# A change to a kernel

A Trainium2 kernel in raw Bass. Each change is traced through the code before it is run; then its result is given, and at the end why.

## The inputs

From the reference program:

~~~python
D_MODEL = 1024
BATCH = 1
SEQ = 256
DEPTH = 1
MLA_HEADS = 8
MLA_NOPE_DIM = 64
MLA_ROPE_DIM = 32
MLA_QK_DIM = MLA_NOPE_DIM + MLA_ROPE_DIM
MLA_V_DIM = 64
MLA_Q_LORA = 256
MLA_KV_LORA = 128
MLA_WIDTH = MLA_HEADS * MLA_V_DIM
MOBA_HEADS = 8
MOBA_HEAD_DIM = 64
MOBA_BLOCK = 256
MOBA_TOPK = 3
MOBA_WIDTH = MOBA_HEADS * MOBA_HEAD_DIM
MIX_WIDTH = MLA_WIDTH + MOBA_WIDTH
IN_SPLITS = [
    MLA_Q_LORA,
    MLA_Q_LORA + MLA_KV_LORA,
    MLA_Q_LORA + MLA_KV_LORA + MLA_ROPE_DIM,
    MLA_Q_LORA + MLA_KV_LORA + MLA_ROPE_DIM + MOBA_WIDTH,
    MLA_Q_LORA + MLA_KV_LORA + MLA_ROPE_DIM + 2 * MOBA_WIDTH,
]
IN_WIDTH = MLA_Q_LORA + MLA_KV_LORA + MLA_ROPE_DIM + 3 * MOBA_WIDTH
ROPE_THETA = 10000.0
NORM_EPS = 1e-6
ATTN_Q_BLOCK = 128
MOBA_Q_CHUNK = 16
N_GROUPS = 4
EXPERTS_PER_GROUP = 8
N_EXPERTS = N_GROUPS * EXPERTS_PER_GROUP
EXPERT_TOPK = 2
EXPERT_HIDDEN = 256
MOE_ROW_BLOCK = 256
kernel_name = 'hymba_style_mla_moba_hiermoe_block'
def setup_inputs(seed: int = 0) -> dict:
    key = jax.random.key(seed)
    ks = jax.random.split(key, 32)
    f32 = jnp.float32
    L = DEPTH
    def dense(k, shape, fan_in):
        return jax.random.normal(k, shape, f32) * fan_in ** -0.5
    def gain(k, n):
        return 1.0 + 0.02 * jax.random.normal(k, (L, n), f32)
    return {
        'x': jax.random.normal(ks[0], (BATCH, SEQ, D_MODEL), f32),
        'attn_norm_g': gain(ks[1], D_MODEL),
        'w_in': dense(ks[2], (L, D_MODEL, IN_WIDTH), D_MODEL),
        'mla_q_lat_g': gain(ks[3], MLA_Q_LORA),
        'w_q_up': dense(ks[4], (L, MLA_Q_LORA, MLA_HEADS * MLA_QK_DIM), MLA_Q_LORA),
        'mla_kv_lat_g': gain(ks[5], MLA_KV_LORA),
        'w_kv_up': dense(ks[6], (L, MLA_KV_LORA, MLA_HEADS * (MLA_NOPE_DIM + MLA_V_DIM)), MLA_KV_LORA),
        'mla_q_head_g': gain(ks[7], MLA_QK_DIM),
        'mla_k_head_g': gain(ks[8], MLA_QK_DIM),
        'moba_q_head_g': gain(ks[9], MOBA_HEAD_DIM),
        'moba_k_head_g': gain(ks[10], MOBA_HEAD_DIM),
        'out_norm_mla_g': gain(ks[11], MLA_WIDTH),
        'out_norm_moba_g': gain(ks[12], MOBA_WIDTH),
        'w_out': dense(ks[13], (L, MIX_WIDTH, D_MODEL), MIX_WIDTH),
        'ffn_norm_g': gain(ks[14], D_MODEL),
        'w_router_group': dense(ks[15], (L, D_MODEL, N_GROUPS), D_MODEL),
        'b_router_group': 0.01 * jax.random.normal(ks[16], (L, N_GROUPS), f32),
        'w_router_expert': dense(ks[17], (L, D_MODEL, N_EXPERTS), D_MODEL),
        'b_router_expert': 0.01 * jax.random.normal(ks[18], (L, N_EXPERTS), f32),
        'w_gate': dense(ks[19], (L, N_EXPERTS, D_MODEL, EXPERT_HIDDEN), D_MODEL),
        'w_up': dense(ks[20], (L, N_EXPERTS, D_MODEL, EXPERT_HIDDEN), D_MODEL),
        'w_down': dense(ks[21], (L, N_EXPERTS, EXPERT_HIDDEN, D_MODEL), EXPERT_HIDDEN),
    }
def setup_inputs(seed=0):
    import zlib
    import numpy as np
    out = dict(_drawn_inputs(seed))
    spreads = {}
    factors = {'mla_q_lat_g': 4.153,
     'mla_q_head_g': 4.225,
     'mla_k_head_g': 3.032,
     'moba_q_head_g': 4.926,
     'moba_k_head_g': 3.533,
     'out_norm_mla_g': 3.508,
     'out_norm_moba_g': 3.921,
     'ffn_norm_g': 2.683,
     'b_router_group': 8.0,
     'b_router_expert': 5.717}
    for name, (base, spread) in spreads.items():
        noise = np.random.default_rng([zlib.crc32(name.encode()), seed]).standard_normal(out[name].shape)
        drawn = base * np.exp(spread * noise) if base else spread * noise
        out[name] = jnp.asarray(drawn.astype(out[name].dtype))
    for name, factor in factors.items():
        out[name] = (out[name] * factor).astype(out[name].dtype)
    return out
~~~

## The kernel

This version passes the check below. Parts that the changes do not touch are left out, as marked.

~~~python
from contextlib import ExitStack
import numpy as np
import concourse.bass as bass
from concourse import mybir
P = 128
S = 256
NT = S // P
D = 1024
KT = D // P
H = 8
NOPE, RD, QK = 64, 32, 96
DH = 64
QL, KVL = 256, 128
IN_W = QL + KVL + RD + 3 * H * DH
C0 = QL + KVL + RD
NG, EPG = 4, 8
NE = NG * EPG
HID = 256
C = 32
EB = P // C
NB = NE // EB
OVC = S // C - 1
OVB = 2 * S // C // EB
OFF = 1000.0
EPS = 1e-6
NEG = -1.0e30
SLOT = 3 * KT * HID
KEY = S
# ... lines 29 to 31 left out
ALU = mybir.AluOpType
ACT = mybir.ActivationFunctionType
AX = mybir.AxisListType
CI, CM, CR, CS = 0, 128, 256, 384
CONST_W = CS + C
ROPE_W = 2 * DH + 2 * RD
def shape_constants():
# ... lines 39 to 43 left out
    c[:, CS:CS + C] = np.tile(np.eye(C), (P // C, 1))
# ... lines 45 to 51 left out
def layer(nc, a, out):
    with ExitStack() as ctx:
        def sb(name, shape, dt=F32):
            return ctx.enter_context(nc.sbuf_tensor(name, shape, dt))
        def sem(name):
            return ctx.enter_context(nc.semaphore(name))
        ring = sb("ring", [P, EB * SLOT])
        w_in = ring[:, EB * SLOT - KT * IN_W:EB * SLOT].rearrange("p (k n) -> p k n", k=KT)
# ... lines 60 to 64 left out
        actT = sb("actT", [P, KT, S])
        hn = actT[:, :, :].rearrange("p k n -> p (k n)").rearrange("p (t k n) -> p t k n", t=NT, k=KT)
        const = sb("const", [P, CONST_W])
        ident = const[:, CI:CI + P]
        rope = sb("rope", [P, NT, ROPE_W])
        zone = sb("zone", [P, 2 * H * QK + 2 * H * QK + H * P + NT * C0 + NT * H * DH + NT * H * P + 2 * H * DH])
        z0 = 0
        def in_zone(n):
            nonlocal z0
            z0 += n
            return zone[:, z0 - n:z0]
# ... lines 76 to 84 left out
        mq = sb("mq", [P, NT, H * DH])
# ... lines 86 to 105 left out
        gf = sb("gf", [P, KT])
        go = sb("go", [P, KT])
        gql = sb("gql", [P, 2])
        gkvl = sb("gkvl", [P, 1])
        g_row = sb("g_row", [P, 2 * QK + 2 * DH])
        b_row = sb("b_row", [P, NG + NE])
# ... lines 112 to 117 left out
        eps = sb("eps", [P, 1])
        ones = sb("ones", [P, P])
        st = sb("st", [P, 160])
# ... lines 121 to 124 left out
        rt = mq[:, :, :].rearrange("p t n -> p (t n)")
# ... lines 126 to 133 left out
        W = NE * OVC
# ... lines 135 to 140 left out
        def scratch_of(lo, n):
            return rt[:, lo:lo + NT * n].rearrange("p (t n) -> p t n", t=NT)
# ... lines 143 to 156 left out
        assert z0 <= zone.shape[1]
        zeros = y_sb[:, 0:256].bitcast(BF16)
        ov = mk_flat[:, 616:616 + 3 * P]
        there, place = [rt[:, 384 + n * W:384 + (n + 1) * W] for n in range(2)]
        scratch = ka_flat[:, 3 * W + OVB * P:4 * W + OVB * P]
        B = [ctx.enter_context(nc.psum_tensor(f"bank{i}", [P, 512], F32)) for i in range(8)]
        names = """const_in gains_in wup_in wout_in wr_in setup pool_const tables
            gx_in x_rt rx_ready xT_done actT_ready proj_done raw_ready lat_rt latn_ready latT_done latT_ready
            lift_done raw2_ready mv_ready sq_done red_done rt_done swap_done heads_ready headT_done headT_act headT_dve
            score_done max_ready exp_done pT_done pT_even pT_odd pv_done o_ready o_rt oT_done mixT_ready
            outp_done x1b_ready x1_ready x1_rt hT_done h2T_ready logit_done hn_ready lg_ready r_exp r_max rank_in rank_done
            key_ready keybc_done keybc_ready hot_ready gath_done xg_ready up_done u_ready fold_done sil_ready g_ready
            down_done y_dve y_act back_ready scat_done weight_ready nb_ready ovk_ready ovt_done ov_ready y_out
# ... lines 170 to 183 left out
        def ms_h(u):
            return st_h[:, 16 * u:16 * u + 8]
        def r_h(u):
            return st_h[:, 16 * u + 8:16 * u + 16]
        UNITS = [("mq", 0), ("mk", 0), ("mq", 1), ("mk", 1), ("qa", 0), ("ka", 0), ("qa", 1), ("ka", 1)]
        RAW = {("mq", 0): 3, ("mq", 1): 4, ("mk", 0): 5, ("mk", 1): 6}
        RAW2 = {("qa", 0): 2, ("ka", 0): 4, ("qa", 1): 6, ("ka", 1): 8}
        def wait_raw(eng, unit):
            if unit in RAW:
                eng.wait_ge(s["raw_ready"], RAW[unit])
            else:
                eng.wait_ge(s["raw2_ready"], RAW2[unit])
        class Steps:
            def __init__(self, eng, name):
                self.eng, self.sem, self.n = eng, s[name], 0
            def __call__(self, ins):
                self.n += 1
                ins.then_inc(self.sem, 1)
                self.eng.wait_ge(self.sem, self.n)
        def load_expert(eng, i, e):
            base = i * SLOT
            n = KT * HID
            for j, w in enumerate((a["w_gate"], a["w_up"])):
                eng.dma_start(ring[:, base + j * n:base + (j + 1) * n],
                              w[0, e].rearrange("(p k) n -> p (k n)", k=KT)).then_inc(gu_in[i], 16)
        def load_down(eng, i, e):
            base = i * SLOT + 2 * KT * HID
            eng.dma_start(ring[:, base:base + 2 * D].rearrange("p (j n) -> p j n", j=2),
                          a["w_down"][0, e].rearrange("(j p) n -> p j n", j=2)).then_inc(dn_in[i], 16)
        TURNS = [(u, 0) for u in range(4)] + [(u, n) for u in range(4, 8) for n in range(2)]
        def turn_of(n):
            u, half = TURNS[n]
            kind, t = UNITS[u]
            full = {"mq": mqT, "mk": mkT, "qa": qaT, "ka": kaT}[kind]
            w = P if kind[0] == "m" else QK
            return u, half, full[0:w, 4 * half:4 * half + 4, t * P:(t + 1) * P], (6, 2, 7, 3)[n] if n < 4 else 7
        def head_turned(eng, n):
            _, _, dst, bank = turn_of(n)
            eng.wait_ge(s["headT_done"], n + 1)
            copy = eng.tensor_copy if n % 2 else eng.copy
            copy(dst, B[bank][0:dst.shape[0], :].rearrange("p (h s) -> p h s", h=4)).then_inc(s[("headT_act", "headT_dve")[n % 2]], 1)
        def head_pT(eng, h):
            eng.wait_ge(s["pT_done"], h + 1)
            if h >= 3:
                eng.wait_ge(s["pv_done"], h - 2)
            copy = eng.copy if h % 2 else eng.tensor_copy
            copy(pT_sb[:, h % 3, :], B[2 + h % 2][:, 0:3 * P]).then_inc(s[("pT_even", "pT_odd")[h % 2]], 1)
        block = ctx.enter_context(nc.Block())
        @block.sync
        def _(sp):
            sp.dma_start(x_sb[:, 0, :], a["x"][0, 0:P, :]).then_inc(x_in[0], 16)
            sp.dma_start(const[:, :], a["consts"]).then_inc(s["const_in"], 16)
            sp.dma_start(x_sb[:, 1, :], a["x"][0, P:2 * P, :]).then_inc(x_in[1], 16)
            sp.dma_start(gx[:, :], a["attn_norm_g"][0].rearrange("(p k) -> p k", k=KT)).then_inc(s["gx_in"], 16)
            w = a["w_in"][0].rearrange("(p k) n -> p k n", k=KT)
            for k in range(KT):
                sp.dma_start(w_in[:, k, :], w[:, k, :]).then_inc(win_in[k], 16)
            sp.dma_start(wup[:, 0:2 * H * QK], a["w_q_up"][0].rearrange("(p k) n -> p (k n)", k=2)).then_inc(s["wup_in"], 16)
            sp.dma_start(w_kvup, a["w_kv_up"][0]).then_inc(s["wup_in"], 16)
            for g in range(2):
                sp.dma_start(w_out[:, 4 * g:4 * g + 4, :], a["w_out"][0, 512 * g:512 * g + 512, :].rearrange("(p k) n -> p k n", k=4)).then_inc(s["wout_in"], 16)
            sp.wait_ge(s["proj_done"], 8)
            for i in (2, 3):
                load_expert(sp, i, i - 2)
                load_down(sp, i, i - 2)
            sp.wait_ge(s["headT_done"], 4)
            for dst, src in ((w_r[:, :, 0:NG], a["w_router_group"]), (w_r[:, :, NG:], a["w_router_expert"])):
                sp.dma_start(dst, src[0].rearrange("(p k) n -> p k n", k=KT)).then_inc(s["wr_in"], 16)
            sp.wait_ge(s["pv_done"], 2 * H)
            for x in range(2):
                for j, w in enumerate((a["w_gate"], a["w_up"])):
                    sp.dma_start(spares[x][:, j * KT * HID:(j + 1) * KT * HID], w[0, EB + x].rearrange("(p k) n -> p (k n)", k=KT)).then_inc(gu_spare[x], 16)
                sp.dma_start(spare_down[x], a["w_down"][0, EB + x].rearrange("(j p) n -> p j n", j=2)).then_inc(dn_spare[x], 16)
            sp.wait_ge(s["outp_done"], 8)
            for i in (0, 1):
                load_expert(sp, i, i + 2)
                load_down(sp, i, i + 2)
            def reload(i, last, e):
                sp.wait_ge(s["up_done"], last + 1)
                load_expert(sp, i, e)
                sp.wait_ge(s["down_done"], last + 1)
                load_down(sp, i, e)
            for last, (i, e) in enumerate(((2, EB + 2), (3, EB + 3), (0, 2 * EB), (1, 2 * EB + 1))):
                reload(i, last, e)
            with sp.Fori(2, NB - 1) as b:
                for i in (2, 3):
                    reload(i, EB * b - EB + i, EB * b + i)
                for i in (0, 1):
                    reload(i, EB * b + i, EB * b + EB + i)
            for i in (2, 3):
                reload(i, EB * (NB - 2) + i, EB * (NB - 1) + i)
            sp.wait_ge(s["nb_ready"], 1)
            n_ov = sp.value_load(nb_i[0:1, 0:1], min_val=0, max_val=OVB)
            with sp.If(n_ov > 0):
                sp.wait_ge(s["ov_ready"], 1)
                with sp.Fori(0, n_ov) as v:
                    for i in range(EB):
                        e = sp.value_load(eid_i[0:1, bass.ds(EB * v + i, 1)], min_val=0, max_val=NE - 1)
                        sp.wait_ge(s["up_done"], EB * v + EB * NB - EB + i + 1)
                        for j, w in enumerate((a["w_gate"], a["w_up"])):
                            sp.dma_start(ring[:, i * SLOT + j * KT * HID:i * SLOT + (j + 1) * KT * HID],
                                         w[0].rearrange("e (p k) n -> p e (k n)", k=KT)[:, bass.ds(e, 1), :]).then_inc(gu_in[i], 16)
                        sp.wait_ge(s["down_done"], EB * v + EB * NB - EB + i + 1)
                        sp.dma_start(down_w[i], a["w_down"][0].rearrange("e (j p) n -> p (e j) n", j=2)[:, bass.ds(2 * e, 2), :]).then_inc(dn_in[i], 16)
            for t in range(NT):
                for hf in range(2):
                    sp.wait_ge(s["y_out"], 2 * t + hf + 1)
                    sp.dma_start(out[0, t * P:(t + 1) * P, 512 * hf:512 * hf + 512], staged[:, t, 512 * hf:512 * hf + 512]).then_inc(s["y_stored"], 16)
            sp.wait_ge(s["y_stored"], 16 * 4)
        @block.gpsimd
        def _(pool):
            step = Steps(pool, "pool_step")
            gains = [(gql[:, :], a["mla_q_lat_g"][0].rearrange("(p k) -> p k", k=2)),
                     (gkvl[:, :], a["mla_kv_lat_g"][0].rearrange("(p k) -> p k", k=1)),
                     (g_row[:, 0:QK], a["mla_q_head_g"].to_broadcast([P, QK])),
                     (g_row[:, QK:2 * QK], a["mla_k_head_g"].to_broadcast([P, QK])),
                     (g_row[:, 2 * QK:2 * QK + DH], a["moba_q_head_g"].to_broadcast([P, DH])),
                     (g_row[:, 2 * QK + DH:], a["moba_k_head_g"].to_broadcast([P, DH])),
                     (go[:, 0:4], a["out_norm_mla_g"][0].rearrange("(p k) -> p k", k=4)),
                     (go[:, 4:8], a["out_norm_moba_g"][0].rearrange("(p k) -> p k", k=4)),
                     (gf[:, :], a["ffn_norm_g"][0].rearrange("(p k) -> p k", k=KT)),
                     (b_row[:, 0:NG], a["b_router_group"].to_broadcast([P, NG])),
                     (b_row[:, NG:], a["b_router_expert"].to_broadcast([P, NE])),
                     (rope[:, :, :], a["rope"].rearrange("(t p) n -> p t n", p=P))]
            for dst, src in gains:
                pool.dma_start(dst, src).then_inc(s["gains_in"], 16)
            pool.wait_ge(s["gains_in"], 16 * 12)
            gq, gk = g_row[:, 0:QK], g_row[:, QK:2 * QK]
            for n, g in enumerate((g_row[:, 2 * QK:2 * QK + DH], g_row[:, 2 * QK + DH:])):
                for t in range(NT):
                    pool.tensor_tensor(tc_m[:, n, t, :], rope[:, t, 0:DH], g, ALU.mult)
                    for h0, h1 in ((0, DH // 2), (DH // 2, 0)):
                        pool.tensor_tensor(ts_m[:, n, t, h0:h0 + DH // 2], rope[:, t, DH + h0:DH + h0 + DH // 2],
# ... lines 317 to 326 left out
            for u, (kind, t) in enumerate(UNITS):
# ... lines 328 to 330 left out
                if kind in ("mq", "mk"):
# ... lines 332 to 338 left out
                    pool.wait_ge(s["sq_done"], u + 1)
                    pool.tensor_tensor(x, x, tc_m[:, n, t, :].unsqueeze(1).to_broadcast([P, H, DH]), ALU.mult).then_inc(s["swap_done"], 1)
                elif kind == "qa":
                    x = qa[:, t, :].rearrange("p (h d) -> p h d", h=H)
# ... lines 343 to 347 left out
                    pool.wait_ge(s["sq_done"], u + 1)
                    pool.tensor_tensor(x, x, tc_a[:, 0, t, :].unsqueeze(1).to_broadcast([P, H, QK]), ALU.mult).then_inc(s["swap_done"], 1)
                else:
                    for h0, h1 in ((0, RD // 2), (RD // 2, 0)):
# ... lines 352 to 355 left out
                    pool.tensor_tensor(ka[:, t, :].rearrange("p (h d) -> p h d", h=H)[:, :, 0:NOPE],
                                       kva[:, t, :].rearrange("p (h d) -> p h d", h=H)[:, :, 0:NOPE],
                                       tc_a[:, 1, t, 0:NOPE].unsqueeze(1).to_broadcast([P, H, NOPE]), ALU.mult).then_inc(s["swap_done"], 1)
            pool.wait_ge(s["headT_done"], len(TURNS))
            pool.iota(slot_row[:, 0:NB, :].rearrange("p b (i c) -> p (b i) c", c=C), [[KEY, NE], [1, C]], base=0,
                      channel_multiplier=0, allow_small_or_imprecise_dtypes=True)
# ... lines 362 to 374 left out
            for i in range(EB):
                ap = ov_pick[:, :, C * i:C * i + C]
                ins = pool.affine_select(out=ap, in_=ap, compare_op=ALU.not_equal, fill=1.0, base=-i,
                                         pattern=[[-EB, OVB], [0, C]], channel_multiplier=1)
            ins.then_inc(s["pool_const"], 1)
        @block.scalar
        def _(act):
            step = Steps(act, "act_step")
            act.wait_ge(s["setup"], 1)
            step(act.activation(st[:, 156:157], eps[:, 0:1], ACT.Sqrt))
            for t in range(NT):
# ... lines 386 to 388 left out
                step(ins)
            act.activation(ms_x, ms_x, ACT.Sqrt, bias=eps[:, 0:1]).then_inc(s["x_rt"], 1)
            act.wait_ge(s["rx_ready"], 1)
            def projected(dst, bank, t):
                return act.activation(dst, bank, ACT.Copy, scale=r_x[:, t:t + 1])
            for t in range(NT):
# ... lines 395 to 399 left out
                step(act.activation(sq[:, t, QL + KVL:C0], lat[:, t, QL + KVL:C0], ACT.Square, scale=QK ** -0.5,
                                    accum_out=ms_pe[:, t:t + 1]))
            act.activation(st_l[:, 0:4], st_l[:, 0:4], ACT.Sqrt, bias=eps[:, 0:1]).then_inc(s["lat_rt"], 1)
            for t in range(NT):
                act.wait_ge(s["proj_done"], 3 + t)
                projected(mq[:, t, :], B[6 + t][:, :], t).then_inc(s["raw_ready"], 1)
            def square(u):
                kind, t = UNITS[u]
                if u >= 2:
                    act.wait_ge(s["red_done"], u - 1)
                d = DH if kind[0] == "m" else QK
                x = {"mq": mq, "mk": mk, "qa": qa, "ka": kva}[kind][:, t, :].rearrange("p (h d) -> p h d", h=H)
                w = NOPE if kind == "ka" else d
                wait_raw(act, (kind, t))
                act.activation(sq[:, u % 2, 0:H * w].rearrange("p (h d) -> p h d", h=H), x[:, :, 0:w], ACT.Square,
                               scale=d ** -0.5).then_inc(s["sq_done"], 1)
            def root(u):
                act.wait_ge(s["red_done"], u + 1)
                act.activation(ms_h(u), ms_h(u), ACT.Sqrt, bias=eps[:, 0:1]).then_inc(s["rt_done"], 1)
            square(0)
            for t in range(NT):
# ... lines 421 to 430 left out
            for n, (dst, bank) in enumerate(lifted):
                act.wait_ge(s["lift_done"], n + 1)
                t, hf = n // 4, n % 2
                w = H * QK // 2 if dst is qa else 512
                act.copy(dst[:, t, hf * w:hf * w + w], B[bank][:, 0:w]).then_inc(s["raw2_ready"], 1)
                if n == 3:
                    square(4)
                    square(5)
                    root(4)
                    root(5)
            square(6)
            square(7)
            root(6)
            root(7)
            for t in range(NT):
                act.wait_ge(s["proj_done"], 7 + t)
                projected(mv[:, t, :], B[4 + t][:, :], t).then_inc(s["mv_ready"], 1)
            step(act.activation(st[:, 156:157], eps[:, 0:1], ACT.Exp))
            head_turned(act, 0)
            head_turned(act, 2)
            def group_squares(g):
                for t in range(NT):
                    act.wait_ge(s["o_ready"], (3 + t, 1 + t)[g])
                    act.activation(junk[:, t, :], xn[:, t, 4 * g:4 * g + 4, :].rearrange("p k n -> p (k n)"),
                                   ACT.Square, scale=512 ** -0.5, accum_out=ms_o[:, t, g:g + 1]).then_inc(s["act_sq"], 1)
            for i in range(2 * H + 3):
# ... lines 457 to 459 left out
                    if i >= 4:
                        act.wait_ge(s["pT_done"], i - 3)
                    for t in range(NT):
                        ins = act.activation(p_sb[:, i % 4, t * P:(2 * t + 1) * P], s_sb[:, i % 3, t * P:(2 * t + 1) * P],
                                             ACT.Exp, bias=nmx[:, i, t:t + 1], scale=scale, accum_out=rsum[:, t, i:i + 1])
                    ins.then_inc(s["exp_done"], 1)
                if i < 8 and i % 2 == 0:
                    head_turned(act, 4 + i)
                if i >= 3 and (i - 3) % 2:
                    head_pT(act, i - 3)
                if i == H + 6:
                    group_squares(1)
            step(act.activation(st[:, 156:157], eps[:, 0:1], ACT.Sqrt))
            group_squares(0)
            act.wait_ge(s["act_sq"], 4)
            act.activation(st_o[:, 0:4], st_o[:, 0:4], ACT.Sqrt, bias=eps[:, 0:1]).then_inc(s["o_rt"], 1)
            for t in range(NT):
                act.wait_ge(s["x1_ready"], 2 * t + 2)
                ins = act.activation(x_sb[:, t, :], xn[:, t, :, :].rearrange("p k n -> p (k n)"), ACT.Square, scale=D ** -0.5,
                                     accum_out=ms_f[:, t:t + 1])
                step(ins)
                act.activation(ms_f[:, t:t + 1], ms_f[:, t:t + 1], ACT.Sqrt, bias=eps[:, 0:1]).then_inc(s["x1_rt"], 1)
            step(act.activation(st[:, 156:157], eps[:, 0:1], ACT.Exp))
            act.wait_ge(s["logit_done"], 2)
# ... lines 484 to 495 left out
            def key_rows():
                for n in range(2):
                    act.wait_ge(s["keybc_done"], n + 1)
                    ins = act.copy(key_bc[:, 2 * n:2 * n + 2, :, :].rearrange("p a t n -> p (a t n)"), B[(7, 4)[n]][:, :])
                ins.then_inc(s["keybc_ready"], 1)
            def outputs_down(b, i, first):
                act.wait_ge(s["down_done"], EB * b + i + 1)
                if i == 0 and not first:
                    act.wait_ge(s["scat_done"], 4 * b)
                for q in (2, 3):
                    ins = act.copy(y_sb[C * i:C * i + C, 256 * q:256 * q + 256], B[7][C * q:C * q + C, 0:256])
                ins.then_inc(s["y_act"], 1)
# ... lines 508 to 531 left out
        def _(pe_):
            pe_.wait_ge(s["const_in"], 16)
            for t in range(NT):
                pe_.wait_ge(x_in[t], 16)
# ... lines 536 to 544 left out
                for c in range(2):
                    for t in range(NT):
                        ins = pe_.matmul(B[4 + 2 * c + t][:, 0:col[c + 1] - col[c]], actT[:, k, t * P:(t + 1) * P],
                                         w_in[:, k, col[c]:col[c + 1]], start=(k == 0), stop=(k == KT - 1))
                        if k == KT - 1:
                            ins.then_inc(s["proj_done"], 1)
            def project(c, banks):
                for t in range(NT):
                    for k in range(KT):
                        ins = pe_.matmul(B[banks[t]][:, :], actT[:, k, t * P:(t + 1) * P],
                                         w_in[:, k, col[c]:col[c + 1]], start=(k == 0), stop=(k == KT - 1))
                    ins.then_inc(s["proj_done"], 1)
            project(2, (0, 1))
            pe_.wait_ge(s["latn_ready"], 1)
            for k in range(2):
                for t in range(NT):
                    ins = pe_.transpose(B[2][:, k * S + t * P:k * S + (t + 1) * P], latn[:, t, k, :], ident)
            ins.then_inc(s["latT_done"], 1)
            for t in range(NT):
                ins = pe_.transpose(B[3][:, t * P:(t + 1) * P], latn[:, t, 2, :], ident)
            ins.then_inc(s["latT_done"], 1)
            pe_.wait_ge(s["latT_ready"], 2)
            pe_.wait_ge(s["wup_in"], 32)
            for t in range(NT):
                pe_.wait_ge(s["raw_ready"], (2, 4)[t])
# ... lines 570 to 574 left out
                if t:
                    pe_.wait_ge(s["raw_ready"], 6)
                for hf in range(2):
                    pe_.matmul(B[(2, 0)[t] + hf][:, :], latT[:, 2, t * P:(t + 1) * P], w_kvup[:, 512 * hf:512 * hf + 512],
                               start=True, stop=True).then_inc(s["lift_done"], 1)
            pe_.wait_ge(s["raw2_ready"], 2)
            project(3, (4, 5))
            def head_turn(n):
                u, half, dst, bank = turn_of(n)
                kind, t = UNITS[u]
                pe_.wait_ge(s["heads_ready"], u + 1)
                if n == 0:
                    pe_.wait_ge(s["raw2_ready"], 8)
                if n >= 5:
                    pe_.wait_ge(s[("headT_dve", "headT_act")[n % 2]], (n + 1) // 2)
                if n == 4:
                    pe_.wait_ge(s["headT_act"], 2)
                src = {"mq": mq, "mk": mk, "qa": qa, "ka": ka}[kind][:, t, :].rearrange("p (h d) -> p h d", d=dst.shape[0])
                for j in range(4):
                    ins = pe_.transpose(B[bank][0:dst.shape[0], j * P:(j + 1) * P], src[:, 4 * half + j, :], ident)
                ins.then_inc(s["headT_done"], 1)
            for n in range(4):
                head_turn(n)
            pe_.wait_ge(s["mv_ready"], 2)
            pe_.wait_ge(s["headT_act"], 2)
            pe_.wait_ge(s["headT_dve"], 2)
            score_bank = (0, 1, 6)
            def scores(h):
                if h >= 3:
                    pe_.wait_ge(s["max_ready"], h - 2)
                if h == H:
                    pe_.wait_ge(s["headT_act"], 6)
                    pe_.wait_ge(s["headT_dve"], 6)
                if h < H:
                    p0 = 64 * (h % 2)
                    q, k = mqT[p0:p0 + DH, h // 2, :], mkT[p0:p0 + DH, h // 2, :]
                else:
                    q, k = qaT[0:QK, h - H, :], kaT[0:QK, h - H, :]
                for t in range(NT):
                    ins = pe_.matmul(B[score_bank[h % 3]][:, t * P:(2 * t + 1) * P], q[:, t * P:(t + 1) * P], k[:, 0:(t + 1) * P], start=True, stop=True)
                ins.then_inc(s["score_done"], 1)
            def turn(h):
                pe_.wait_ge(s["exp_done"], h + 1)
                if h >= 2:
                    pe_.wait_ge(s[("pT_even", "pT_odd")[h % 2]], h // 2)
                for j in range(3):
                    ins = pe_.transpose(B[2 + h % 2][:, j * P:(j + 1) * P], p_sb[:, h % 4, j * P:(j + 1) * P], ident)
                ins.then_inc(s["pT_done"], 1)
            def values(h):
                pe_.wait_ge(s[("pT_even", "pT_odd")[h % 2]], h // 2 + 1)
                g, hh = h // H, h % H
                v = [mv[:, t, DH * hh:DH * hh + DH] if g == 0 else kva[:, t, P * hh + NOPE:P * hh + P] for t in range(NT)]
                if h == H:
                    pe_.wait_ge(s["o_ready"], 1)
                o = [B[((4, 5), (7, 4))[g][t]][:, DH * hh:DH * hh + DH] for t in range(NT)]
                pe_.matmul(o[0], pT_sb[:, h % 3, 0:P], v[0], start=True, stop=True)
                pe_.matmul(o[1], pT_sb[:, h % 3, P:2 * P], v[0], start=True, stop=False)
                pe_.matmul(o[1], pT_sb[:, h % 3, 2 * P:3 * P], v[1], start=False, stop=True).then_inc(s["pv_done"], 1)
            def output_turn(n, bank):
                g, t = 1 - n // 2, n % 2
                for k in range(4):
                    ins = pe_.transpose(B[bank][:, k * P:(k + 1) * P], xn[:, t, 4 * g + k, :], ident)
                ins.then_inc(s["oT_done"], 1)
            for i in range(2 * H + 5):
                if i < 2 * H:
                    scores(i)
                if 3 <= i < 2 * H + 3:
                    turn(i - 3)
                if i >= 5:
                    values(i - 5)
                if i < 8:
                    head_turn(4 + i)
                if i == H + 6:
                    pe_.wait_ge(s["o_ready"], 2)
                    output_turn(0, 5)
                if i == H + 8:
                    pe_.wait_ge(s["mixT_ready"], 1)
                    output_turn(1, 5)
            pe_.wait_ge(s["wout_in"], 32)
            def project_out(g, t, banks):
                for hf in range(2):
                    for k in range(4 * g, 4 * g + 4):
                        ins = pe_.matmul(B[banks[hf]][:, :], actT[:, k, t * P:(t + 1) * P], w_out[:, k, 512 * hf:512 * hf + 512],
                                         start=(k == 4 * g), stop=(k == 4 * g + 3))
                    ins.then_inc(s["outp_done"], 1)
# ... lines 660 to 673 left out
            for t in range(NT):
                pe_.wait_ge(s["x1_ready"], 2 * t + 2)
                for hf in range(2):
                    for k in range(4):
                        ins = pe_.transpose(B[((0, 1), (6, 5))[t][hf]][:, k * P:(k + 1) * P], xn[:, t, 4 * hf + k, :], ident)
                    ins.then_inc(s["hT_done"], 1)
            pe_.wait_ge(s["wr_in"], 32)
            for t in range(NT):
                pe_.wait_ge(s["h2T_ready"], 2 * t + 2)
# ... lines 683 to 690 left out
            pe_.matmul(B[2][:, 2 * NE:3 * NE], ones[:, :], m01[:, 0, :], start=True, stop=False)
            pe_.matmul(B[2][:, 2 * NE:3 * NE], ones[:, :], m01[:, 1, :], start=False, stop=True).then_inc(s["rank_done"], 1)
            acc = [[B[2 * t + hf] for hf in range(2)] for t in range(NT)]
            def gather(part):
                for k in range(4):
                    for t in range(NT):
                        ins = pe_.matmul(B[5 - part][:, k * P:(k + 1) * P], hn[:, t, 4 * part + k, :], hot[:, t, :],
                                         start=(t == 0), stop=(t == NT - 1))
                ins.then_inc(s["gath_done"], 1)
# ... lines 700 to 703 left out
            def key_rows():
                pe_.wait_ge(s["key_ready"], 1)
                pe_.wait_ge(s["weight_ready"], 1)
                for n in range(2):
# ... lines 708 to 711 left out
                    ins.then_inc(s["keybc_done"], 1)
                pe_.wait_ge(s["setup"], 2)
                for t in range(NT):
                    for hf in range(2):
# ... lines 716 to 735 left out
            def fold(n, first):
                pe_.wait_ge(s["u_ready"], n + 1)
                if not first:
                    pe_.wait_ge(s["g_ready"], n)
                for c in range(4):
                    ins = pe_.matmul(B[6][:, C * c:C * c + C], u_sb[:, P * c:P * c + P], const[:, CS:CS + C], start=True, stop=True)
                ins.then_inc(s["fold_done"], 1)
# ... lines 743 to 762 left out
            def scatter(b):
                pe_.wait_ge(s["y_dve"], EB * b + EB)
                pe_.wait_ge(s["y_act"], EB * b + EB)
                pe_.wait_ge(s["back_ready"], b + 1)
                for t in range(NT):
                    for hf in range(2):
                        ins = pe_.matmul(acc[t][hf][:, :], back[:, t * P:(t + 1) * P], y_sb[:, 512 * hf:512 * hf + 512],
                                         start=False, stop=False, skip_group_check=True)
                        ins.then_inc(s["scat_done"], 1)
# ... lines 772 to 802 left out
            with pe_.If(n_ov > 0):
# ... lines 804 to 806 left out
                for b in range(OVB):
                    pe_.matmul(B[6][:, b:b + 1], ov_pick[:, b, :], ov[:, P:P + 1], start=True, stop=True)
                pe_.matmul(B[6][:, P:P + EB * OVB], ov[:, 2 * P:3 * P], const[:, CI:CI + EB * OVB], start=True, stop=True).then_inc(s["ovt_done"], 1)
                with pe_.Fori(0, n_ov) as v:
                    batch(v + NB, gathered=False, ahead=False)
        @block.vector
        def _(dve):
            step = Steps(dve, "dve_step")
            dve.memset(eps[:, :], EPS)
            dve.memset(ones[:, :], 1.0).then_inc(s["setup"], 1)
            def turned(n, gain, bank, done, t, k, ready):
                dve.wait_ge(s[done], n + 1)
                dve.tensor_tensor(actT[:, k:k + 4, t * P:(t + 1) * P], B[bank][:, :].rearrange("p (k n) -> p k n", k=4),
                                  gain[:, k:k + 4].unsqueeze(2).to_broadcast([P, 4, P]), ALU.mult).then_inc(s[ready], 1)
            def permuted(x):
                return x.rearrange("p (n k) -> p k n", k=KT)
            dve.wait_ge(s["gx_in"], 16)
            for n in range(4):
                turned(n, gx, n, "xT_done", n // 2, 4 * (n % 2), "actT_ready")
            dve.wait_ge(s["x_rt"], 1)
            dve.reciprocal(r_x, ms_x).then_inc(s["rx_ready"], 1)
            dve.wait_ge(s["gains_in"], 16 * 12)
            dve.wait_ge(s["lat_rt"], 1)
            step(dve.reciprocal(st_l[:, 4:8], st_l[:, 0:4]))
            for t in range(NT):
                dve.tensor_scalar(latn[:, t, 0:2, :], lat[:, t, 0:QL].rearrange("p (n k) -> p k n", k=2), r_l[:, t, 0:1], None, ALU.mult)
                ins = dve.tensor_scalar(latn[:, t, 2, :], lat[:, t, QL:QL + KVL], r_l[:, t, 1:2], None, ALU.mult)
            ins.then_inc(s["latn_ready"], 1)
            def head_norm(u):
                kind, t = UNITS[u]
                d = DH if kind[0] == "m" else QK
                w = NOPE if kind == "ka" else d
                dve.wait_ge(s["sq_done"], u + 1)
                ins = dve.tensor_reduce(ms_h(u), sq[:, u % 2, 0:H * w].rearrange("p (h d) -> p h d", h=H), AX.X, ALU.add)
                if kind == "ka":
                    step(ins)
                    ins = dve.tensor_scalar(ms_h(u), ms_h(u), ms_pe[:, t:t + 1], None, ALU.add)
                ins.then_inc(s["red_done"], 1)
            def head_scale(u):
# ... lines 846 to 858 left out
                    x = ka[:, t, :].rearrange("p (h d) -> p h d", h=H)
                    dve.tensor_copy(x[:, :, NOPE:QK], pe[:, t, 0, :].unsqueeze(1).to_broadcast([P, H, RD]))
                    d = QK
                step(dve.reciprocal(r_h(u), ms_h(u)))
                dve.tensor_tensor(x, x, r_h(u).unsqueeze(2).to_broadcast([P, H, d]), ALU.mult).then_inc(s["heads_ready"], 1)
            head_norm(0)
            for n, (lo, gain) in enumerate(((0, gql), (2, gkvl))):
                dve.wait_ge(s["latT_done"], n + 1)
                m = 2 - n
                dve.tensor_tensor(latT[:, lo:lo + m, :], B[2 + n][:, 0:m * S].rearrange("p (k n) -> p k n", k=m),
                                  gain[:, :].unsqueeze(2).to_broadcast([P, m, S]), ALU.mult).then_inc(s["latT_ready"], 1)
            head_norm(1)
            for u in range(len(UNITS)):
# ... lines 872 to 874 left out
            def mask_max(h):
                scale = (DH if h < H else QK) ** -0.5
                dve.wait_ge(s["score_done"], h + 1)
                if h >= 3:
                    dve.wait_ge(s["exp_done"], h - 2)
                tri = const[:, CM:CM + P]
                sc, dst = B[(0, 1, 6)[h % 3]], s_sb[:, h % 3, :]
                dve.tensor_tensor_reduce(dst[:, 0:P], sc[:, 0:P], tri, 1.0, NEG, ALU.add, ALU.max, mx[:, h, 0:1])
                step(dve.tensor_tensor_reduce(dst[:, P:3 * P], sc[:, P:3 * P], wide_mask(), 1.0, NEG, ALU.add, ALU.max, mx[:, h, 1:2]))
                dve.tensor_scalar(nmx[:, h, :], mx[:, h, :], -scale, None, ALU.mult).then_inc(s["max_ready"], 1)
            def wide_mask():
                return rt[:, 768:1024]
            def outputs(g):
                dve.wait_ge(s["pv_done"], H * g + H)
                step(dve.reciprocal(rsum[:, :, H * g:H * g + H], rsum[:, :, H * g:H * g + H]))
                for t in range(NT):
                    dve.tensor_tensor(xn[:, t, 4 * (1 - g):4 * (1 - g) + 4, :].rearrange("p k (h q) -> p k h q", h=H),
                                      B[((4, 5), (7, 4))[g][t]][:, :].rearrange("p (h q k) -> p k h q", h=H, k=4),
                                      rsum[:, t, H * g:H * g + H].unsqueeze(1).unsqueeze(3).to_broadcast([P, 4, H, DH // 4]),
                                      ALU.mult).then_inc(s["o_ready"], 1)
            head_turned(dve, 1)
            head_turned(dve, 3)
            dve.memset(wide_mask()[:, 0:P], 0.0)
            step(dve.tensor_copy(wide_mask()[:, P:2 * P], const[:, CM:CM + P]))
            for i in range(2 * H + 3):
                if i < 2 * H:
                    mask_max(i)
                if i < 8 and i % 2:
                    head_turned(dve, 4 + i)
                if i >= 3 and (i - 3) % 2 == 0:
# ... lines 905 to 910 left out
            outputs(1)
            def add_group(g, t, banks, first):
                for hf in range(2):
                    dve.wait_ge(s["outp_done"], first + hf + 1)
                    x = x_sb[:, t, 512 * hf:512 * hf + 512]
                    if g == 1:
                        dve.scalar_tensor_tensor(out=x, in0=B[banks[hf]][:, :], scalar=r_o[:, t, 1:2], in1=x,
                                                 op0=ALU.mult, op1=ALU.add).then_inc(s["x1b_ready"], 1)
                    else:
                        dve.wait_ge(s["x1b_ready"], 2 * t + hf + 1)
                        dve.scalar_tensor_tensor(out=xn[:, t, :, 64 * hf:64 * hf + 64], in0=permuted(B[banks[hf]][:, :]),
                                                 scalar=r_o[:, t, 0:1], in1=permuted(x), op0=ALU.mult, op1=ALU.add).then_inc(s["x1_ready"], 1)
# ... lines 923 to 934 left out
            step(dve.reciprocal(r_f, ms_f))
            dve.memset(zeros, 0.0).then_inc(s["setup"], 1)
            dve.memset(glog[:, :, NG:], NEG)
            dve.wait_ge(s["pool_const"], 1)
            for t in range(NT):
                dve.wait_ge(s["logit_done"], t + 1)
# ... lines 941 to 944 left out
            def both(make):
                make(0)
                step(make(1))
# ... lines 948 to 979 left out
            def one_hot(b):
                row = slot_row[:, bass.ds(b, 1), :].rearrange("p b n -> p (b n)")
                for t in range(NT):
                    dve.tensor_scalar(hot[:, t, :], row, key_w[:, 0, t:t + 1], None, ALU.is_equal)
                return row
            def one_hot_add(row):
                for t in range(NT):
                    ins = dve.scalar_tensor_tensor(out=hot[:, t, :], in0=row, scalar=key_w[:, 1, t:t + 1], in1=hot[:, t, :],
                                                   op0=ALU.is_equal, op1=ALU.add)
                ins.then_inc(s["hot_ready"], 1)
# ... lines 990 to 992 left out
            def gathered_out(part, value):
                dve.wait_ge(s["gath_done"], value)
                dve.tensor_tensor(xg[:, 4 * part:4 * part + 4, :], B[5 - part][:, :].rearrange("p (k n) -> p k n", k=4),
                                  gf[:, 4 * part:4 * part + 4].unsqueeze(2).to_broadcast([P, 4, P]), ALU.mult).then_inc(s["xg_ready"], 1)
# ... lines 997 to 1036 left out
            def product(n, first):
                dve.wait_ge(s["sil_ready"], n + 1)
                if not first:
                    dve.wait_ge(s["down_done"], n)
                dve.tensor_tensor(gT, sil.rearrange("p (j n) -> p j n", j=2), B[6][:, 2 * C:4 * C].rearrange("p (j n) -> p j n", j=2),
                                  ALU.mult).then_inc(s["g_ready"], 1)
            def outputs_up(b, i):
                dve.wait_ge(s["down_done"], EB * b + i + 1)
                for q in (0, 1):
                    ins = dve.tensor_copy(y_sb[C * i:C * i + C, 256 * q:256 * q + 256], B[7][C * q:C * q + C, 0:256])
                ins.then_inc(s["y_dve"], 1)
# ... lines 1048 to 1095 left out
_SHAPES = "x attn_norm_g w_in mla_q_lat_g w_q_up mla_kv_lat_g w_kv_up mla_q_head_g mla_k_head_g moba_q_head_g moba_k_head_g out_norm_mla_g out_norm_moba_g w_out ffn_norm_g w_router_group b_router_group w_router_expert b_router_expert w_gate w_up w_down".split()
def kernel(**inputs):
    import concourse.bacc as bacc
    from concourse.bass_utils import run_bass_kernel_spmd
    nc = bacc.Bacc("TRN2", target_bir_lowering=False, num_devices=1)
    arrays = {n: np.ascontiguousarray(inputs[n]) for n in _SHAPES}
    arrays["consts"], arrays["rope"] = shape_constants()
    arrays = {f"in_{n}": v for n, v in arrays.items()}
    aps = {n[3:]: nc.dram_tensor(n, v.shape, mybir.dt.from_np(v.dtype), kind="ExternalInput").ap() for n, v in arrays.items()}
    out = nc.dram_tensor("y", (1, S, D), F32, kind="ExternalOutput").ap()
    layer(nc, aps, out)
    r = run_bass_kernel_spmd(nc, [arrays], core_ids=[0])
    return r.results[0]["y"]
~~~

## The check

Each version is built for the chip and then run in the instruction-level simulator with its race detector on. The run must end, and the outputs must be finite and agree with the reference within bounds. A version can fail by a data race, a semaphore race, a deadlock, NaN or inf, wrong values, a read of memory that it has not written, or a refusal by the build. The simulator fills memory that was never written with NaN and refuses most reads of bytes that still belong to an earlier tile.

## Change 1, to the kernel above

~~~diff
--- before.py
+++ after.py
@@ -160,7 +160,7 @@
         there, place = [rt[:, 384 + n * W:384 + (n + 1) * W] for n in range(2)]
         scratch = ka_flat[:, 3 * W + OVB * P:4 * W + OVB * P]
         B = [ctx.enter_context(nc.psum_tensor(f"bank{i}", [P, 512], F32)) for i in range(8)]
-        names = """const_in gains_in wup_in wout_in wr_in setup pool_const tables
+        names = """const_in rope_in lat_gains_in late_gains_in wup_in wout_in wr_in setup pool_const tables
             gx_in x_rt rx_ready xT_done actT_ready proj_done raw_ready lat_rt latn_ready latT_done latT_ready
             lift_done raw2_ready mv_ready sq_done red_done rt_done swap_done heads_ready headT_done headT_act headT_dve
             score_done max_ready exp_done pT_done pT_even pT_odd pv_done o_ready o_rt oT_done mixT_ready
@@ -235,13 +235,28 @@
             sp.dma_start(const[:, :], a["consts"]).then_inc(s["const_in"], 16)
             sp.dma_start(x_sb[:, 1, :], a["x"][0, P:2 * P, :]).then_inc(x_in[1], 16)
             sp.dma_start(gx[:, :], a["attn_norm_g"][0].rearrange("(p k) -> p k", k=KT)).then_inc(s["gx_in"], 16)
+            between = {1: [(rope[:, :, :], a["rope"].rearrange("(t p) n -> p t n", p=P), "rope_in"),
+                           (g_row[:, 2 * QK:2 * QK + DH], a["moba_q_head_g"].to_broadcast([P, DH]), "rope_in"),
+                           (g_row[:, 2 * QK + DH:], a["moba_k_head_g"].to_broadcast([P, DH]), "rope_in")],
+                       3: [(g_row[:, 0:QK], a["mla_q_head_g"].to_broadcast([P, QK]), "rope_in"),
+                           (g_row[:, QK:2 * QK], a["mla_k_head_g"].to_broadcast([P, QK]), "rope_in")],
+                       5: [(gql[:, :], a["mla_q_lat_g"][0].rearrange("(p k) -> p k", k=2), "lat_gains_in"),
+                           (gkvl[:, :], a["mla_kv_lat_g"][0].rearrange("(p k) -> p k", k=1), "lat_gains_in")]}
             w = a["w_in"][0].rearrange("(p k) n -> p k n", k=KT)
             for k in range(KT):
                 sp.dma_start(w_in[:, k, :], w[:, k, :]).then_inc(win_in[k], 16)
+                for dst, src, signal in between.get(k, ()):
+                    sp.dma_start(dst, src).then_inc(s[signal], 16)
             sp.dma_start(wup[:, 0:2 * H * QK], a["w_q_up"][0].rearrange("(p k) n -> p (k n)", k=2)).then_inc(s["wup_in"], 16)
             sp.dma_start(w_kvup, a["w_kv_up"][0]).then_inc(s["wup_in"], 16)
             for g in range(2):
                 sp.dma_start(w_out[:, 4 * g:4 * g + 4, :], a["w_out"][0, 512 * g:512 * g + 512, :].rearrange("(p k) n -> p k n", k=4)).then_inc(s["wout_in"], 16)
+            for dst, src in ((go[:, 0:4], a["out_norm_mla_g"][0].rearrange("(p k) -> p k", k=4)),
+                             (go[:, 4:8], a["out_norm_moba_g"][0].rearrange("(p k) -> p k", k=4)),
+                             (gf[:, :], a["ffn_norm_g"][0].rearrange("(p k) -> p k", k=KT)),
+                             (b_row[:, 0:NG], a["b_router_group"].to_broadcast([P, NG])),
+                             (b_row[:, NG:], a["b_router_expert"].to_broadcast([P, NE]))):
+                sp.dma_start(dst, src).then_inc(s["late_gains_in"], 16)
             sp.wait_ge(s["proj_done"], 8)
             for i in (2, 3):
                 load_expert(sp, i, i - 2)
@@ -293,21 +308,7 @@
         @block.gpsimd
         def _(pool):
             step = Steps(pool, "pool_step")
-            gains = [(gql[:, :], a["mla_q_lat_g"][0].rearrange("(p k) -> p k", k=2)),
-                     (gkvl[:, :], a["mla_kv_lat_g"][0].rearrange("(p k) -> p k", k=1)),
-                     (g_row[:, 0:QK], a["mla_q_head_g"].to_broadcast([P, QK])),
-                     (g_row[:, QK:2 * QK], a["mla_k_head_g"].to_broadcast([P, QK])),
-                     (g_row[:, 2 * QK:2 * QK + DH], a["moba_q_head_g"].to_broadcast([P, DH])),
-                     (g_row[:, 2 * QK + DH:], a["moba_k_head_g"].to_broadcast([P, DH])),
-                     (go[:, 0:4], a["out_norm_mla_g"][0].rearrange("(p k) -> p k", k=4)),
-                     (go[:, 4:8], a["out_norm_moba_g"][0].rearrange("(p k) -> p k", k=4)),
-                     (gf[:, :], a["ffn_norm_g"][0].rearrange("(p k) -> p k", k=KT)),
-                     (b_row[:, 0:NG], a["b_router_group"].to_broadcast([P, NG])),
-                     (b_row[:, NG:], a["b_router_expert"].to_broadcast([P, NE])),
-                     (rope[:, :, :], a["rope"].rearrange("(t p) n -> p t n", p=P))]
-            for dst, src in gains:
-                pool.dma_start(dst, src).then_inc(s["gains_in"], 16)
-            pool.wait_ge(s["gains_in"], 16 * 12)
+            pool.wait_ge(s["rope_in"], 16 * 5)
             gq, gk = g_row[:, 0:QK], g_row[:, QK:2 * QK]
             for n, g in enumerate((g_row[:, 2 * QK:2 * QK + DH], g_row[:, 2 * QK + DH:])):
                 for t in range(NT):
@@ -442,10 +443,11 @@
             square(7)
             root(6)
             root(7)
-            for t in range(NT):
+            step(act.activation(st[:, 156:157], eps[:, 0:1], ACT.Exp))
+            def moba_v(t):
                 act.wait_ge(s["proj_done"], 7 + t)
                 projected(mv[:, t, :], B[4 + t][:, :], t).then_inc(s["mv_ready"], 1)
-            step(act.activation(st[:, 156:157], eps[:, 0:1], ACT.Exp))
+            moba_v(0)
             head_turned(act, 0)
             head_turned(act, 2)
             def group_squares(g):
@@ -463,6 +465,8 @@
                         ins = act.activation(p_sb[:, i % 4, t * P:(2 * t + 1) * P], s_sb[:, i % 3, t * P:(2 * t + 1) * P],
                                              ACT.Exp, bias=nmx[:, i, t:t + 1], scale=scale, accum_out=rsum[:, t, i:i + 1])
                     ins.then_inc(s["exp_done"], 1)
+                if i == 1:
+                    moba_v(1)
                 if i < 8 and i % 2 == 0:
                     head_turned(act, 4 + i)
                 if i >= 3 and (i - 3) % 2:
@@ -548,13 +552,14 @@
                                          w_in[:, k, col[c]:col[c + 1]], start=(k == 0), stop=(k == KT - 1))
                         if k == KT - 1:
                             ins.then_inc(s["proj_done"], 1)
-            def project(c, banks):
-                for t in range(NT):
-                    for k in range(KT):
-                        ins = pe_.matmul(B[banks[t]][:, :], actT[:, k, t * P:(t + 1) * P],
-                                         w_in[:, k, col[c]:col[c + 1]], start=(k == 0), stop=(k == KT - 1))
+            def project(c, t, bank, k0=0, k1=KT):
+                for k in range(k0, k1):
+                    ins = pe_.matmul(B[bank][:, :], actT[:, k, t * P:(t + 1) * P], w_in[:, k, col[c]:col[c + 1]],
+                                     start=(k == 0), stop=(k == KT - 1))
+                if k1 == KT:
                     ins.then_inc(s["proj_done"], 1)
-            project(2, (0, 1))
+            for t in range(NT):
+                project(2, t, t)
             pe_.wait_ge(s["latn_ready"], 1)
             for k in range(2):
                 for t in range(NT):
@@ -578,7 +583,7 @@
                     pe_.matmul(B[(2, 0)[t] + hf][:, :], latT[:, 2, t * P:(t + 1) * P], w_kvup[:, 512 * hf:512 * hf + 512],
                                start=True, stop=True).then_inc(s["lift_done"], 1)
             pe_.wait_ge(s["raw2_ready"], 2)
-            project(3, (4, 5))
+            project(3, 0, 4)
             def head_turn(n):
                 u, half, dst, bank = turn_of(n)
                 kind, t = UNITS[u]
@@ -595,10 +600,11 @@
                 ins.then_inc(s["headT_done"], 1)
             for n in range(4):
                 head_turn(n)
-            pe_.wait_ge(s["mv_ready"], 2)
+            project(3, 1, 5, 0, 2)
             pe_.wait_ge(s["headT_act"], 2)
             pe_.wait_ge(s["headT_dve"], 2)
             score_bank = (0, 1, 6)
+            V_SLICES = ((2, 4), (4, 6), (6, KT))
             def scores(h):
                 if h >= 3:
                     pe_.wait_ge(s["max_ready"], h - 2)
@@ -640,8 +646,12 @@
                     scores(i)
                 if 3 <= i < 2 * H + 3:
                     turn(i - 3)
+                if i == 5:
+                    pe_.wait_ge(s["mv_ready"], 2)
                 if i >= 5:
                     values(i - 5)
+                if i < len(V_SLICES):
+                    project(3, 1, 5, *V_SLICES[i])
                 if i < 8:
                     head_turn(4 + i)
                 if i == H + 6:
@@ -825,7 +835,6 @@
                 turned(n, gx, n, "xT_done", n // 2, 4 * (n % 2), "actT_ready")
             dve.wait_ge(s["x_rt"], 1)
             dve.reciprocal(r_x, ms_x).then_inc(s["rx_ready"], 1)
-            dve.wait_ge(s["gains_in"], 16 * 12)
             dve.wait_ge(s["lat_rt"], 1)
             step(dve.reciprocal(st_l[:, 4:8], st_l[:, 0:4]))
             for t in range(NT):
@@ -862,6 +871,7 @@
                 step(dve.reciprocal(r_h(u), ms_h(u)))
                 dve.tensor_tensor(x, x, r_h(u).unsqueeze(2).to_broadcast([P, H, d]), ALU.mult).then_inc(s["heads_ready"], 1)
             head_norm(0)
+            dve.wait_ge(s["lat_gains_in"], 16 * 2)
             for n, (lo, gain) in enumerate(((0, gql), (2, gkvl))):
                 dve.wait_ge(s["latT_done"], n + 1)
                 m = 2 - n
@@ -892,10 +902,11 @@
                                       B[((4, 5), (7, 4))[g][t]][:, :].rearrange("p (h q k) -> p k h q", h=H, k=4),
                                       rsum[:, t, H * g:H * g + H].unsqueeze(1).unsqueeze(3).to_broadcast([P, 4, H, DH // 4]),
                                       ALU.mult).then_inc(s["o_ready"], 1)
+            dve.wait_ge(s["late_gains_in"], 16 * 5)
+            dve.memset(wide_mask()[:, 0:P], 0.0)
+            step(dve.tensor_copy(wide_mask()[:, P:2 * P], const[:, CM:CM + P]))
             head_turned(dve, 1)
             head_turned(dve, 3)
-            dve.memset(wide_mask()[:, 0:P], 0.0)
-            step(dve.tensor_copy(wide_mask()[:, P:2 * P], const[:, CM:CM + P]))
             for i in range(2 * H + 3):
                 if i < 2 * H:
                     mask_max(i)
~~~

### Trace

1. The diff, in order.
- Names: adds `rope_in`, `lat_gains_in`, `late_gains_in`. `gains_in` goes.
- SP: five loads on `rope_in` (rope, four parts of `g_row`) and two on `lat_gains_in` (`gql`, `gkvl`), between the `w_in` slices. Five on `late_gains_in` (`go` twice, `gf`, `b_row` twice) after `w_out`.
- Pool: its twelve DMAs and the 16*12 wait go. `rope_in >= 80` comes.
- ACT: the Exp warm-up moves ahead of the V copies. `moba_v(0)` stays before the turns, `moba_v(1)` goes into loop trip 1.
- PE: `project` takes one t, a bank and a k range. `project(3, 0, 4)` stays, and t=1 in bank 5 is cut into k 0-2, 2-4, 4-6, 6-8. The `mv_ready` 2 wait moves to i=5.
- DVE: the `gains_in` wait goes. `lat_gains_in >= 32` and `late_gains_in >= 80` come. The `wide_mask()` writes move ahead of `head_turned(dve, 1)` and `head_turned(dve, 3)`.

2. Gain semaphores. Can a wait be met by the wrong DMAs? `rope_in` gets 5 increments of 16 and is awaited at 80. `lat_gains_in` gets 2 and is awaited at 32. `late_gains_in` gets 5 and is awaited at 80. The Trainium skill's page on DMA bandwidth and descriptors says that only a full count proves that the data landed, since engines finish independently. Each wait is for the full total, so partial fills cannot mislead it.

3. Who reads the gains? `gql` and `gkvl` are read in the `latT` multiplies after `dve.wait_ge(s["lat_gains_in"], 16 * 2)`. `go`, `gf` and `b_row` come after the attention loop, behind the late wait, in the printed DVE code. Pool reads `g_row` and `rope` after its own wait. `head_scale` is partly left out. Any table it reads there cannot be checked here.

4. SP order. Does the late load sit behind a wait that needs it? The five late loads precede `sp.wait_ge(s["proj_done"], 8)`, so DVE's late wait depends on no later SP step. `proj_done` 8 now arrives at PE trip i=2. The expert loads into ring slots 2 and 3 still follow the last read of `w_in`.

5. Split V projection. t=1 runs k=0,1 with `start` at k=0, then 2,3 at i=0, 4,5 at i=1, and 6,7 at i=2 with `stop` at k=7 and the increment (`k1 == KT`). Does another group clear bank 5 between slices? Trips 0-2 write score banks 0, 1, 6 and head-turn bank 7, while turns 0-3 used 6, 2, 7, 3. `values(0)` is the first other writer of bank 5 at i=5, after `mv_ready` 2. The accumulation bits of bank 5 are undisturbed, and all eight k values are covered.

6. Does the new ACT wait close a cycle? ACT trip 1 waits for `proj_done` 8, given by PE at i=2 after `scores(2)`, which has no `max_ready` wait. Before that, PE's `head_turn(5)` at i=1 needs `headT_act` 3. ACT's `head_turned(act, 4)` in trip 0 gives it on `headT_done` 5, from `head_turn(4)` at PE i=0. That one needs `headT_act` 2, given before the loop. `head_turn(6)` comes after slice (6, 8). PE then needs `exp_done` 1 at i=3 and `mv_ready` 2 at i=5. By then ACT has passed trip 1. No cycle is seen.

7. Bank 4: `moba_v(0)` waits for `proj_done` 7 and reads it. `values(0)` writes it after `mv_ready` 2, and ACT increments in queue order, so the read is finished. The early Exp warm-up only writes `st[:, 156:157]`, and a `step` follows.

8. The moved mask. `wide_mask()` is `rt[:, 768:1024]`, and `rt = mq[:, :, :].rearrange("p t n -> p (t n)")`. `mq` is `[P, 2, 512]`, so columns 768 to 1023 are `mq[:, 1, 256:512]`. Who still reads these? UNITS[2] is ("mq", 1), so `head_turn(2)` has t=1, bank 7 and `dst.shape[0]` 128. Its source is four blocks of 128 columns, j=0..3. Blocks j=2 and j=3 are exactly columns 256 to 511 of `mq[:, 1]`, the mask's bytes.

9. What orders the DVE write after that read? Before the change, `head_turned(dve, 1)` waited for `headT_done` 2 and `head_turned(dve, 3)` for 4. The second stood before the memset, and 4 covers turn 2, which gives the third increment. Now the memset comes first, behind only `late_gains_in`, whose DMAs on SP precede any SP wait on PE.

10. Could an earlier DVE wait imply the transposes? DVE has finished the heads loop, needing `sq_done`, the roots and `swap_done` up to unit 7. ACT's `square(7)` and `root(7)` need `raw2_ready` and `red_done`. Pool's printed unit-loop waits are `sq_done`, and its `headT_done` wait stands after the loop. PE reaches `head_turn(0)` only on `raw2_ready` 8, after `project(3, 0, 4)`, and signals back to DVE only through `headT_done`. `lift_done` and `latT_done` lie before the turns. So the printed lines hold no chain from `head_turn(2)` to the memset. Lines inside `head_scale` and the Pool loop are left out.

11. The other direction is ordered: `heads_ready` 3 puts the unit 2 scaling before the transposes. Only the overwrite after the read is open. Should the write land first, Q blocks j=2,3 for the second token tile would be 0.0 and causal-mask values, giving wrong scores as well. If PE happens to run ahead, the values are right and only the missing order remains.

12. Does the mask's own source hold up? `const[:, CM:CM + P]` was loaded before PE's first transposes, and DVE has waited on PE's `xT_done`, so that read is ordered. The mask is used by `mask_max` after its `step`.

13. Weighing. Gain loads, split projection and ACT order close. The moved `dve.memset(wide_mask()[:, 0:P], 0.0)` and the copy beside it write `mq[:, 1, 256:512]` with no wait on the PE transposes of turn 2. The missing order holds on every schedule, while wrong values depend on timing. The forecast is a data race in SBUF between DVE's mask write and PE's read of `mq`.

Verdict before the run: it fails with a data race (chance of passing: 6 in 100).

### Result

The version failed with a data race.

~~~text
RaceCondition: Single-core race (core 0)
WRITE(mq) without proper synchronization with prior op READ(mq) which is PE instruction #101, but this WRITE is only synchronized with PE instructions through #82.
Prior Instruction I-983 :  PE Matmult out=[dt.float32@bank7_set+256:[[512, 128], [1, 128]]] in=[dt.float32@const_set:[[416, 128], [1, 128]], dt.float32@mq_set+768:[[1024, 128], [1, 128]]] start_tensor_calc=True stop_tensor_calc=True is_transpose=True tile_size=(128, 128) tile_position=(0, 0) 
Current Instruction I-2235 : DVE Memset wait:S[late_gains_in]>=80 out=[dt.float32@mq_set+768:[[1024, 128], [1, 128]]] mode=Const constant=0 
~~~

## Trying a fix

Steps 8 and 9 found it: PE #101 (I-983) is the j=2 transpose of turn 2, reading `mq_set+768`; DVE's memset I-2235 is ordered only through PE #82. A `headT_done` 3 wait must precede both mask writes; it keeps their new place ahead of the copies.

~~~diff
--- before.py
+++ after.py
@@ -904,4 +904,5 @@
                                       ALU.mult).then_inc(s["o_ready"], 1)
             dve.wait_ge(s["late_gains_in"], 16 * 5)
+            dve.wait_ge(s["headT_done"], 3)
             dve.memset(wide_mask()[:, 0:P], 0.0)
             step(dve.tensor_copy(wide_mask()[:, P:2 * P], const[:, CM:CM + P]))
~~~

The third `headT_done` increment sits on turn 2's last transpose, so the wait covers blocks j=2 and j=3 before the memset and the copy. PE's first three turns need only `raw2_ready` 8 and `heads_ready`, all given earlier, so no cycle arises. No space or count changes. The remaining risk is a second fault hidden behind this one, such as a left-out alias touched by the later V slices. A pass is likely. Chance of passing: 87 in 100.

The patched version passed the check.

The run confirms that `headT_done` 3 orders both mask writes; the patched version was not run on a chip. The patch cures the fault and keeps the mask writes ahead of the copies. It gives up an overlap: turn 1's copy can no longer start before turn 2 ends. "must precede" is too strong: the two mask lines could also go back behind `head_turned(dve, 3)`, whose wait is for 4.

## Why change 1 failed

The rule that decides the case is that independent engines need a semaphore between one engine's read and another's later overwrite of the same bytes. It comes from the architecture page of the Trainium skill. Before the change the mask lines had no wait of their own: the wait inside `head_turned(dve, 3)` protected them. The values on a chip could be wrong: a memset that lands before the transposes read would zero the query columns of heads 4 and 5 in the second token tile (not run).

The trace in hindsight. The forecast was right, and the message names the pair it predicted. Steps 8 to 10 decided it, and they hold. One side remark in step 3 is not supported: no printed DVE line reads `go` or `b_row`, and `go` is probably read inside the attention loop, since PE waits for `mixT_ready` 1 at i=16, before the last `pv_done` that `outputs(1)` after the DVE loop needs. The late wait stands before the loop, so the conclusion holds. The recount agrees: 7 and 8 for `proj_done`, 3 for turn 2, 80, 32 and 80 for the gains. Step 3 left open the left-out lines of `head_scale`, and step 10 those and the left-out lines of the Pool loop. The message settles the doubt of step 10, since the left-out lines supply no order either. The patched version passed, which supports the closings on gains, the split projection and ACT order in the simulator.

To carry over. When a write into an aliased view is moved ahead of a wait on the same engine, map the view to its real columns and check whether that wait was what ordered it after another engine's earlier reads or writes of them.
